# A change to a kernel

A Trainium2 kernel in Tile. Each change is traced through the code before it is run; then its result is given, and at the end why.

## The inputs

From the reference program:

~~~python
D_MODEL = 1024
BATCH = 1
SEQ = 1024
DEPTH = 1
DEC_BATCH = 8
DEC_SEQ = 1
PAST_LEN = 8192
PAGE_SIZE = 128
D_LRU = D_MODEL // 2
D_S5 = D_MODEL - D_LRU
D_MIX = D_LRU + D_S5
LRU_HEADS = 8
LRU_HEAD_DIM = D_LRU // LRU_HEADS
CONV_W = 4
LRU_C = 8.0
S5_GROUP = 16
S5_GROUPS = D_S5 // S5_GROUP
S5_STATE = 64
D_FF = int(math.ceil(8 * D_MODEL / 3 / 256)) * 256
EPS = 1e-6
DT_MIN = 1e-3
DT_MAX = 1e-1
kernel_name = 'hymba_rglru_s5_adaln_decode_step'
F32 = jnp.float32
_first_inputs = setup_inputs
_narrow_inputs = setup_inputs
~~~

## The kernel

This version passes the check below. Parts that the changes do not touch are left out, as marked.

~~~python
import math
from contextlib import ExitStack
import concourse.bass as bass
import concourse.tile as tile
from concourse import mybir
from concourse.masks import make_identity
from concourse._compat import with_exitstack
F32 = mybir.dt.float32
F32R = mybir.dt.float32r
I32 = mybir.dt.int32
AF = mybir.ActivationFunctionType
ALU = mybir.AluOpType
ENG = mybir.EngineType
PSUM = bass.MemoryType.PSUM
DRAM = bass.MemoryType.DRAM
P = 128
T = 1024
NS = 8
TT = T + NS
TX = TT + 10
NC = 3
CW = TT // NC
D = 1024
DK = D // P
FF = 2816
NFF = FF // P
GROUPS = (6, 6, 6, 4)
LAST = ((0, 388), (388, 388), (776, 256))
EPS = 1e-6
MAGIC = 1.5 * 2.0 ** 23
# ... lines 31 to 36 left out
PI_SAFE = 3.1415925
PACK = [
# ... lines 39 to 46 left out
PACK_W = _o
@with_exitstack
def body(ctx, tc, a, o):
    nc = tc.nc
    V, S, G, PE = nc.vector, nc.scalar, nc.gpsimd, nc.tensor
    ctx.enter_context(tc.manual_schedule(engines={ENG.PE}))
    cp = ctx.enter_context(tc.tile_pool(name="cp", bufs=1))
    wp = ctx.enter_context(tc.tile_pool(name="wp", bufs=2))
    fp = ctx.enter_context(tc.tile_pool(name="fp", bufs=24))
    pm = ctx.enter_context(tc.tile_pool(name="pm", bufs=5, space=PSUM))
    psm = ctx.enter_context(tc.tile_pool(name="psm", bufs=2, space=PSUM))
    pad = ctx.enter_context(tc.tile_pool(name="pad", bufs=1, space=PSUM))
    dr = ctx.enter_context(tc.tile_pool(name="dr", bufs=1, space=DRAM))
    def tt(out, x, y, op, e=None):
        (e or V).tensor_tensor(out=out, in0=x, in1=y, op=op)
    def mul(out, x, y, e=None):
        tt(out, x, y, ALU.mult, e)
    def add(out, x, y, e=None):
        tt(out, x, y, ALU.add, e)
    def sub(out, x, y, e=None):
        tt(out, x, y, ALU.subtract, e)
    def ts(out, x, s1, op0, s2=None, op1=None):
        if op1 is None:
            V.tensor_scalar(out=out, in0=x, scalar1=s1, scalar2=None, op0=op0)
        else:
            V.tensor_scalar(out=out, in0=x, scalar1=s1, scalar2=s2, op0=op0, op1=op1)
    def stt(out, x, s, op0, y, op1):
        V.scalar_tensor_tensor(out=out, in0=x, scalar=s, in1=y, op0=op0, op1=op1)
    def f(name, w=TX, dt=F32):
        return fp.tile([P, w], dt, tag="F", name=name, padded_shape=[P, TX])
    def small(name):
        return psm.tile([P, 512], F32, tag="sm", name=name)
    def split(hi, lo, src, e=None):
        S.activation(hi, src, AF.Copy)
        tt(lo, src, hi.bitcast(F32), ALU.subtract, e)
    ident = cp.tile([P, P], F32, name="ident")
    make_identity(nc, ident)
    ones = cp.tile([P, P], F32, name="ones")
    G.memset(ones, 1.0)
    epst = cp.tile([P, 1], F32, name="epst")
    G.memset(epst, EPS)
    hpit = cp.tile([P, 1], F32, name="hpit")
    G.memset(hpit, math.pi / 2)
    sct = cp.tile([P, DK, 32], F32, name="sct")
    G.memset(sct, 0.0)
    pk = cp.tile([P, PACK_W], F32, name="pk")
    ct = cp.tile([P, DK, 9], F32, name="ct")
    def par(name):
        s, w = PACK_AT[name]
        return pk[:, s:s + w]
    s5ctx = ExitStack()
    ad = s5ctx.enter_context(tc.tile_pool(name="ad", bufs=2))
    def load_raw(src, name, n=1024):
        wf = wp.tile([P, n], F32, tag="wf", bufs=2, name=f"wf_{name}")
        nc.sync.dma_start(out=wf, in_=src)
        return wf
    def split_w(wf, name, n=1024, pool=None, tags=("wh", "wl"), e=None):
        q = pool or wp
        wh = q.tile([P, n], F32R, tag=tags[0], name=f"wh_{name}")
        wl = q.tile([P, n], F32R, tag=tags[1], name=f"wl_{name}")
        split(wh, wl, wf, e)
        return wh, wl
    def load_w(src, name, n=1024, pool=None, tags=("wh", "wl"), e=None):
        return split_w(load_raw(src, name, n), name, n, pool, tags, e)
    def mm3(ps, w, x, first, last):
        (wh, wl), (xh, xl) = w, x
        PE.matmul(ps, lhsT=wh, rhs=xh, start=first, stop=False)
        PE.matmul(ps, lhsT=wh, rhs=xl, start=False, stop=False)
        PE.matmul(ps, lhsT=wl, rhs=xh, start=False, stop=last)
    def cols(pair, c):
        return tuple(t[:, c * CW:(c + 1) * CW] for t in pair)
    def wcols(pair, k):
        return tuple(t[:, k * P:(k + 1) * P] for t in pair)
    def acc_bank(name, w=CW):
        return pm.tile([P, 512], F32, tag="mm", name=name)[:, 0:w]
    def project(w, xin, nk, c, name, cut=True):
        b = acc_bank(f"{name}_{c}")
        for k in range(nk):
            mm3(b, wcols(w, k), cols(xin[k], c) if cut else xin[k], k == 0, k == nk - 1)
        return b
    hpool = []
    def h_(name, w=TT, dt=F32):
        return hpool[0].tile([P, w], dt, tag="H", name=name)
    def chunk(name, w=CW):
        return hpool[0].tile([P, w], F32, tag="C", bufs=8, name=name)
    def rstd_sums(ss, n, name, w=CW, alloc=None):
        k = -(-w // P)
        pc = small(f"pc_{name}")
        for i in range(k):
            s = min(i * P, w - P)
            for t in ss:
                PE.matmul(pc[:, i:i + 1], lhsT=t[:, s:s + P], rhs=ones[:, 0:1], start=t is ss[0], stop=t is ss[-1])
        r = cp.tile([P, 9], F32, tag="rstd", bufs=2, name=f"rs_{name}")
        S.activation(r[:, 0:k], pc[:, 0:k], AF.Sqrt, bias=epst, scale=1.0 / n)
        V.reciprocal(r[:, 0:k], r[:, 0:k])
        dgs = []
        for c in range(0, k, 3):
            m = min(3, k - c)
            dg = (alloc or chunk)(f"dg_{name}{c}", 3 * P).rearrange("p (a b) -> p a b", a=3)[:, 0:m]
            tt(dg, ident.unsqueeze(1).to_broadcast([P, m, P]), r[:, c:c + m].unsqueeze(2).to_broadcast([P, m, P]),
               ALU.mult)
            dgs.append(dg)
        return dgs
    def rstd_spread(dgs, name, dst, w=CW):
        k = -(-w // P)
        for c in range(0, k, 3):
            m = min(3, k - c)
            e = min(w, (c + m) * P) - c * P
            pb = small(f"pb_{name}{c}")
            for i in range(m):
                l = min(P, e - i * P)
                PE.matmul(pb[:, i * P:i * P + l], lhsT=ones, rhs=dgs[c // 3][:, i, P - l:], start=True, stop=True)
            S.activation(dst[:, c * P:c * P + e], pb[:, 0:e], AF.Copy)
    mod = cp.tile([P, 6, DK, 9], F32, name="mod")
    shf = cp.tile([P, DK, 10], F32, name="shf")
    G.memset(shf, 0.0)
    adab = par("ada_b").rearrange("p (a d) -> p a d", a=6)
    def ada_load(part, i, alloc):
        w = []
        for pc in range(2):
            wf = alloc(f"ad{part}_{i}_{pc}").rearrange("p (a b) -> p a b", a=4)
            nc.sync.dma_start(out=wf, in_=a["ada"][4 * part + i, :, 4 * pc:4 * pc + 4])
            w.append(wf)
        return w
    def ada_dot(w, name):
        pa = pad.tile([P, 512], F32, tag="pa", name=f"pa_{name}")
        for pc in range(2):
            for st in range(4):
                PE.matmul(pa[32 * st:32 * st + 32, 0:256], lhsT=sct[:, 4 * pc + st], rhs=w[pc][:, st],
                          start=pc == 0, stop=pc == 1, tile_position=(0, 32 * st))
        sb = ad.tile([P, 256], F32, tag="adas", bufs=1, name=f"adas_{name}")
        S.activation(sb, pa[:, 0:256], AF.Copy)
        return sb, pa[:, 256:288]
    def ada_sum(sb, pt):
        for i in range(2):
            PE.matmul(pt[:, i * 16:i * 16 + 9], lhsT=sb[:, i * P:(i + 1) * P], rhs=sel[:, 0:9], start=True, stop=True)
    def ada_out(sb, pt, part, i):
        ada_sum(sb, pt)
        d = slice(2 * i, 2 * i + 2)
        dst = mod[:, part, d] if part else shf[:, d, 0:9]
        tt(dst, pt[:, 0:32].rearrange("p (a b) -> p a b", a=2)[:, :, 0:9],
           adab[:, part, d].unsqueeze(2).to_broadcast([P, 2, 9]), ALU.add)
    opening = ExitStack()
    opening.enter_context(tc.manual_schedule(engines={ENG.SP, ENG.Activation, ENG.DVE, ENG.Pool}))
    sp = s5ctx.enter_context(tc.tile_pool(name="sp", bufs=1))
    ebctx = ExitStack()
    eb = ebctx.enter_context(tc.tile_pool(name="eb", bufs=1))
    xs, s_raw, w_raw, sh_raw = [], [], [], []
    def load_x(d):
        xs.append(f(f"x{d}"))
        nc.sync.dma_start(out=xs[d][:, 0:TT], in_=a["xt"][d])
    def load_scale(i):
        s_raw.append(ada_load(1, i, lambda n: f(n, 1024)))
    def load_shift(i):
        pool, tag, n = (ad, "ad", 2) if i in (0, 3) else (eb, "es", 3)
        sh_raw.append(ada_load(0, i, lambda name: pool.tile([P, 1024], F32, tag=tag, bufs=n, name=name)))
    def load_w01(m):
        w_raw.append(eb.tile([P, 1024], F32, tag="w01", bufs=2, name=f"w01_{m}"))
        nc.sync.dma_start(out=w_raw[m], in_=a["w_in"][m])
# ... lines 206 to 226 left out
    sel = cp.tile([P, 16], F32, name="sel")
    add(sel, ident[:, 0:16], ident[:, 32:48])
    add(sel, sel, ident[:, 64:80])
    add(sel, sel, ident[:, 96:112])
    A0, B0, B1, B2 = 24, 12, 20, 12
    tctx = ExitStack()
    tp = tctx.enter_context(tc.tile_pool(name="tp", bufs=10))
    tmpc = [0]
    def tmp(w, dt=F32):
        tmpc[0] += 1
        return (cp if w == 4 else tp).tile([P, w], dt, tag=f"tmp{w}", bufs=10 if w <= 16 else 4, name=f"tmp{w}_{tmpc[0]}")
# ... lines 238 to 260 left out
        t1, t2, t3, t4 = tmp(w), tmp(w), tmp(w), tmp(w)
# ... lines 262 to 275 left out
    dt_ = cp.tile([P, 16], F32, name="dt_")
    mag = cp.tile([P, 16], F32, name="mag")
    rot = cp.tile([P, 2, 8, 16], F32, name="rot")
    apw = cp.tile([P, 2, 16, 9], F32, name="apw")
    apr = cp.tile([P, 2, 16, 8], F32, name="apr")
    fr, fi = cp.tile([P, 16], F32, name="fr"), cp.tile([P, 16], F32, name="fi")
    mag8 = cp.tile([P, 16], F32, name="mag8")
    cl = cp.tile([P, 4], F32, name="cl")
    ncl = cp.tile([P, 4], F32, name="ncl")
    lr, li = par("lr"), par("li")
    rc, rs = rot[:, 0].rearrange("p k q -> p (k q)"), rot[:, 1].rearrange("p k q -> p (k q)")
    x1 = cp.tile([P, 16], F32, name="x1_")
# ... lines 288 to 318 left out
        S.activation(rc, ra, AF.Sin, bias=hpit, scale=-1.0)
# ... lines 320 to 324 left out
        n1, n2 = tmp(128), tmp(128)
# ... lines 326 to 386 left out
    def lru_decay_scale():
        lam = par("lam")
        l1, l2, z, s2, q = tmp(4), tmp(4), tmp(4), tmp(4), tmp(4)
        stt(l1, lam, -1.0, ALU.mult, lam, ALU.min)
        yield
        yield from acc_exp(z, l1, 4)
        ts(l2, z, 2.0, ALU.add)
        yield
        V.reciprocal(l2, l2)
        yield
        mul(z, z, l2)
        yield
        mul(s2, z, z)
        yield
        ts(q, s2, 1.0 / 19, ALU.mult)
        yield
        for k in (17, 15, 13, 11, 9, 7, 5, 3):
            stt(q, q, 1.0 / k, ALU.add, s2, ALU.mult)
            yield
        stt(q, q, 1.0, ALU.add, z, ALU.mult)
        yield
        ts(l1, lam, 0.0, ALU.min, 8.0, ALU.mult)
        yield
        stt(cl, q, -16.0, ALU.mult, l1, ALU.add)
        yield
        ts(ncl, cl, -1.0, ALU.mult)
        yield
    g1 = cp.tile([P, DK, 9], F32, name="g1")
    n1b = cp.tile([P, DK], F32, name="n1b")
    stt(n1b, adab[:, 1], 1.0, ALU.add, par("n1"), ALU.mult)
    bias = cp.tile([P, 12, 9], F32, name="bias")
    hn, sqs = [], []
    ORDER = (2, 0, 1)
    kk = CW // 8
    def in_cols(pair, c):
        return tuple(t[:, 2 * CW:TX] for t in pair) if c == 2 else cols(pair, c)
    def in_bank(name, c):
        return acc_bank(name, CW + 10 if c == 2 else CW)
    early = [(m, c) for m in range(2) for c in range(NC)]
    banks = {mc: (acc_bank if mc[0] == 0 or mc[1] < 2 else lambda n: small(n)[:, 0:CW])(f"u{mc[0]}_{mc[1]}")
             for mc in early}
    def pump(gens, n):
        for _ in range(n):
            for g in list(gens):
                if next(g, gens) is gens:
                    gens.remove(g)
            if not gens:
                break
    def scale_out(i, sb, pt):
        ada_sum(sb, pt)
        for j in range(2):
            d = 2 * i + j
            ts(g1[:, d], pt[:, 16 * j:16 * j + 9], par("n1")[:, d:d + 1], ALU.mult, n1b[:, d:d + 1], ALU.add)
    def stage(d):
        x = xs[d]
        hh, hl = f(f"hnh{d}", dt=F32R), f(f"hnl{d}", dt=F32R)
        hn.append((hh, hl))
        S.activation(hh[:, 0:T], x[:, 0:T], AF.Copy, scale=g1[:, d, 0:1])
        mul(x[:, TT:TT + 8], x[:, T:TT], g1[:, d, 1:9], G)
        mul(hh[:, T:TT], x[:, T:TT], g1[:, d, 1:9], G)
        sub(hl[:, T:TT], x[:, TT:TT + 8], hh[:, T:TT].bitcast(F32), G)
        stt(hl[:, 0:T], x[:, 0:T], g1[:, d, 0:1], ALU.mult, hh[:, 0:T].bitcast(F32), ALU.subtract)
    def t4(name):
        return sp.tile([P, 4, 144], F32, tag="t4", bufs=4, name=name)
    def square(d):
        sqs.append(f(f"sq1_{d}", TT))
        S.activation(sqs[d], xs[d][:, 0:TT], AF.Square)
    def add_square(d, e=None):
        add(sqs[0], sqs[0], sqs[d], e)
    def first(d, m, cs=range(NC)):
        for c in cs:
            mm3(banks[m, c], wcols(w01[m], d), cols(hn[d], c), d == 0, d == DK - 1)
    def in_proj(m, c, w):
        b = in_bank(f"in{m}_{c}", c)
        for k in range(DK):
            mm3(b, wcols(w, k), in_cols(hn[k], c), k == 0, k == DK - 1)
        return b
    ups = {}
    def up_view(m, c):
        n = min((c + 1) * kk, P) - c * kk
        return ups[m][:, 0:T].rearrange("p (j k) -> p k j", j=8)[:, c * kk:c * kk + n], 8 * n
    def kj(t):
        return t.rearrange("p (k j) -> p k j", j=8)
    def evac(m, c, b, plain=False):
        if m not in ups:
            ups[m] = f(f"up{m}", TT)
        v, n = up_view(m, c)
        if plain:
            S.activation(v, kj(b[:, 0:n]), AF.Copy)
            if n < CW:
                S.activation(ups[m][:, T:TT], b[:, n:CW], AF.Copy)
        else:
            rb = rb1[:, c * CW:(c + 1) * CW]
            mul(v, kj(b[:, 0:n]), kj(rb[:, 0:n]))
            if n < CW:
                mul(ups[m][:, T:TT], b[:, n:CW], rb[:, n:CW])
# ... lines 483 to 486 left out
    sb = ada_dot(s_raw[0], "s0")
# ... lines 488 to 495 left out
    sb = ada_dot(s_raw[1], "s1")
# ... lines 497 to 501 left out
    scr, scr2, scr3 = (cp.tile([P, 1], F32, name=f"scr{i}") for i in range(3))
    for i in range(1, 4):
# ... lines 504 to 513 left out
        if i < 3:
            sb = ada_dot(s_raw[i + 1], f"s{i + 1}")
        first(d, 0)
        square(d)
        if i < 3:
            scale_out(i + 1, *sb)
        square(d + 1)
        first(d, 1)
        first(d + 1, 0)
        first(d + 1, 1)
        if i < 3:
            pump(small_b, B0)
    add(sqs[6], sqs[6], sqs[5])
    add(sqs[6], sqs[6], sqs[7])
    add_square(6)
    split_in2 = split_w(w_in[2], "in2", pool=fp, tags=("F", "F"))
    load_shift(2)
    load_shift(3)
    rsb = dict(enumerate(sh_raw))
    rsb[0] = ada_dot(rsb[0], "h0")
    pc1 = small("pc1")
    for i in range(9):
        s = min(i * P, TT - P)
        PE.matmul(pc1[:, i:i + 1], lhsT=sqs[0][:, s:s + P], rhs=ones[:, 0:1], start=True, stop=True)
    pump(small_b, B2)
    bank20 = in_proj(2, 0, split_in2)
    rb1 = f("rb1", TT)
    r1 = cp.tile([P, 9], F32, tag="rstd", bufs=2, name="r1")
    for c in range(NC):
        evac(0, c, banks[0, c], True)
    S.activation(r1, pc1[:, 0:9], AF.Sqrt, bias=epst, scale=1.0 / D)
    V.reciprocal(r1, r1)
    dgs = []
    for c in range(NC):
        dg = t4(f"dg1_{c}").rearrange("p a b -> p (a b)")[:, 0:3 * P].rearrange("p (a b) -> p a b", a=3)
        tt(dg, ident.unsqueeze(1).to_broadcast([P, 3, P]), r1[:, 3 * c:3 * c + 3].unsqueeze(2).to_broadcast([P, 3, P]),
           ALU.mult)
        dgs.append(dg)
    for c in range(NC):
        pb = (small if c == 2 else lambda n: acc_bank(n, 512))(f"pb1_{c}")
        e = min(TT, 3 * (c + 1) * P) - 3 * c * P
        for i in range(3):
            l = min(P, e - i * P)
            PE.matmul(pb[:, i * P:i * P + l], lhsT=ones, rhs=dgs[c][:, i, P - l:], start=True, stop=True)
        S.activation(rb1[:, 3 * c * P:3 * c * P + e], pb[:, 0:e], AF.Copy)
    for c in range(NC):
        evac(1, c, banks[1, c])
    v, _ = ups[0][:, 0:T].rearrange("p (j k) -> p k j", j=8), 0
    mul(v, v, kj(rb1[:, 0:T]))
    mul(ups[0][:, T:TT], ups[0][:, T:TT], rb1[:, T:TT])
    pump(small_b, 999)
    tctx.close()
    nop = [S.activation(scr, epst, AF.Copy), V.tensor_copy(scr2, epst), G.memset(scr3, 0.0)]
    opening.close()
    after = ExitStack()
    for ins in nop:
        after.enter_context(tc.issue_after(ins.ins))
    def take_bias(m, b):
        ts(bias[:, m], b[:, 0:9], 0.0, ALU.add)
    def first_bias():
        pb = small("pbias")
        for m in range(2):
            for k in range(DK):
                PE.matmul(pb[:, 16 * m:16 * m + 9], lhsT=w_raw[m][:, k * P:(k + 1) * P], rhs=shf[:, k, 0:9],
                          start=k == 0, stop=k == DK - 1)
        for m in range(2):
            take_bias(m, pb[:, 16 * m:16 * m + 9])
    def shift_cols(i):
        for d in (2 * i, 2 * i + 1):
            hh, hl = hn[d]
            S.activation(hh[:, TT:TX], shf[:, d], AF.Copy)
            sub(hl[:, TT:TX], shf[:, d], hh[:, TT:TX].bitcast(F32), G)
    def up_done(m):
        up = ups[m]
        S.activation(up[:, 0:T], up[:, 0:T], AF.Identity, bias=bias[:, m, 0:1])
        add(up[:, T:TT], up[:, T:TT], bias[:, m, 1:9], G)
        s5_in(m, up)
    def in_out(m, c, b, dst):
        cc = slice(c * CW, (c + 1) * CW)
        mul(dst[:, cc], b[:, 0:CW], rb1[:, cc])
        if c == 2:
            take_bias(m, b[:, CW:CW + 9])
            add(dst[:, T:TT], dst[:, T:TT], bias[:, m, 1:9], G)
    sp2 = []
    sq = [{} for _ in range(4)]
    etb = sp.tile([P, 2, 16, 16], F32, name="etb")
    eta = sp.tile([P, 2, 16, 8], F32, name="eta")
    def tpl(name):
        return sp.tile([P, 4, P], F32, tag="tpl", bufs=2, name=name)
# ... lines 603 to 619 left out
    fin = sp.tile([P, 2, 16, 9], F32, name="fin")
# ... lines 621 to 631 left out
    yd = [dr.tile([8, P, P], F32, name=f"yd{i}") for i in range(4)]
    ysd = [dr.tile([P, 8], F32, name=f"ysd{i}") for i in range(4)]
    def s5_in_tables(f_):
        q0 = 4 * f_
        bc_ = sp.tile([P, 2, 2, 4, 16], F32, tag="bc", bufs=1, name=f"bc{f_}")
        nc.sync.dma_start(out=bc_, in_=a["s5bc"][f_])
        br, bi = bc_[:, 0, 0], bc_[:, 0, 1]
        bb = sp.tile([P, 2, 4, 16], F32, tag="bb", bufs=1, name=f"bb{f_}")
        bst = sp.tile([P, 8, 32], F32, tag="bst", bufs=1, name=f"bst{f_}")
# ... lines 641 to 643 left out
        w = [sp.tile([P, 4, 16], F32, tag="bw", bufs=2, name=f"bw{i}_{f_}") for i in range(2)]
# ... lines 645 to 654 left out
        pb = sp.tile([P, 4, 2, 8, 16], F32, tag="pbr", bufs=1, name=f"pb{f_}")
# ... lines 656 to 666 left out
        sq[f_].update(bc=bc_, pb=pb, bst=bst)
    def s5_out_tables(f_):
# ... lines 669 to 680 left out
        ost = sp.tile([P, 8, 144], F32, tag="ost", bufs=1, name=f"ost{f_}")
# ... lines 682 to 686 left out
        sq[f_].update(ost=ost)
    def s5_rot(f_):
        q0 = 4 * f_
        et = sp.tile([P, 2, 4, P], F32, tag="et", bufs=1, name=f"et{f_}")
        ev = et.rearrange("p r q (a b) -> p r q a b", b=16)
        A = [eta[:, i, q0:q0 + 4].unsqueeze(3).to_broadcast([P, 4, 8, 16]) for i in range(2)]
        B = [etb[:, i, q0:q0 + 4].unsqueeze(2).to_broadcast([P, 4, 8, 16]) for i in range(2)]
# ... lines 694 to 701 left out
    def s5_turn(f_):
        pb = sq[f_]["pb"]
        pt_ = sp.tile([P, 4, 2, 2, 64], F32, tag="pst", bufs=1, name=f"pst{f_}")
# ... lines 705 to 714 left out
    def s5_toeplitz(f_):
        bst, ost = sq[f_]["bst"], sq[f_]["ost"]
# ... lines 717 to 721 left out
        kt = sp2[0].tile([P, 2, P], F32, tag="kt", bufs=1, name=f"kt{f_}")
# ... lines 723 to 725 left out
        kd = dr.tile([2, 4, 16, P], F32, name=f"kd{f_}")
        for st in range(4):
            nc.sync.dma_start(out=kd[:, st].rearrange("a c k -> c a k"), in_=kt[32 * st:32 * st + 16])
        tm = sp2[0].tile([P, 8, P], F32, tag="tm", bufs=1, name=f"tm{f_}")
# ... lines 730 to 734 left out
    def s5_in(f_, up):
        ud = dr.tile([8, P, P], F32, name=f"ud{f_}")
        usd = dr.tile([P, 8], F32, name=f"usd{f_}")
        nc.sync.dma_start(out=ud.rearrange("j p k -> p j k"), in_=up[:, 0:T].rearrange("p (j k) -> p j k", j=8))
        nc.sync.dma_start(out=usd, in_=up[:, T:TT])
        u = sp2[0].tile([P, 8, 144], F32, tag="u", bufs=2, name=f"u{f_}")
        G.memset(u[:, :, 0:8], 0.0)
        G.memset(u[:, :, 136:144], 0.0)
        nc.sync.dma_start(out=u[:, :, 8:136], in_=ud.rearrange("j (c g) k -> (j c) g k", g=8))
        nc.sync.dma_start(out=u[112:128, :, 0:8], in_=usd.rearrange("(c g) b -> c g b", g=8))
        nc.sync.dma_start(out=u[0:16, :, 136:144], in_=usd.rearrange("(c g) b -> c g b", g=8))
        sq[f_]["u"] = u
    def s5_drive(f_, half):
        pr = sq[f_]
        if half == 0:
            pr["vt"] = sp2[0].tile([P, 2, 4, 136], F32, tag="vt", bufs=1, name=f"vt{f_}")
# ... lines 751 to 762 left out
    def s5_state(f_):
        q0, pr = 4 * f_, sq[f_]
        vt, et = pr["vt"], pr["et"]
# ... lines 766 to 784 left out
        xt_ = sp2[0].tile([P, 8, 136], F32, tag="xt", bufs=1, name=f"xt{f_}")
# ... lines 786 to 795 left out
    def s5_out(f_, half):
        pr = sq[f_]
        if half == 0:
            pr["yg"] = sp2[0].tile([P, 8, 136], F32, tag="yg", bufs=1, name=f"yg{f_}")
# ... lines 800 to 813 left out
    def s5_end():
        nc.sync.dma_start(out=o["o_s5"], in_=fin)
    def gy_load(f_):
        gy = h_(f"gy{f_}")
        nc.sync.dma_start(out=gy[:, 0:T].rearrange("p (j k) -> p j k", j=8), in_=yd[f_].rearrange("j p k -> p j k"))
        nc.sync.dma_start(out=gy[:, T:TT], in_=ysd[f_])
        gh, gl_ = h_(f"gyh{f_}", dt=F32R), h_(f"gyl{f_}", dt=F32R)
        gv = gy[:, 0:T].rearrange("p (j k) -> p k j", j=8)
        hv = gh[:, 0:T].rearrange("p (k j) -> p k j", j=8)
        lv = gl_[:, 0:T].rearrange("p (k j) -> p k j", j=8)
        S.activation(hv, gv, AF.Copy)
        tt(lv, gv, hv.bitcast(F32), ALU.subtract)
        split(gh[:, T:TT], gl_[:, T:TT], gy[:, T:TT])
        return gh, gl_
    def u_out(m, c, b):
        evac(m, c, b)
        if c == 2:
            take_bias(m, b[:, CW:CW + 9])
        if (m, c) in ((3, 1), (3, 2)):
            up_done(m - (c == 1))
    lxs, xc, gt = {}, {}, {}
    ol = cp.tile([P, 4, 36], F32, name="ol")
# ... lines 836 to 854 left out
    def gt_out(m, c, b):
        if c == 2:
            gt[m] = f(f"gt{m}", TT) if m < 3 else h_(f"gt{m}")
        t = gt[m]
        in_out(8 + m, c, b, t)
        if c == 2:
            S.activation(t[:, T:TT], t[:, T:TT], AF.Gelu_apprx_tanh)
        if c == 1:
            S.activation(t[:, 0:T], t[:, 0:T], AF.Gelu_apprx_tanh, bias=bias[:, 8 + m, 0:1])
    rest = [(p, i) for p in (0, 2, 4, 3, 5) for i in range(4)]
    def rest_load(j):
        rsb[j] = ada_load(*rest[j], lambda n: ad.tile([P, 1024], F32, tag="ad", bufs=2, name=n))
    def rest_dot(j):
        rsb[j] = ada_dot(rsb[j], "r%d_%d" % rest[j])
    def rest_out(j):
        p, i = rest[j]
        ada_out(*rsb[j], p, i)
        if p == 0:
            shift_cols(i)
    R0, R1, I0, I1 = 3, 1.25, 4, 5
    CLOSE = 27
    before = {}
    def at(i, fn, *args):
        before.setdefault(i, []).append((fn, args))
    SEQ = [(2, 0), (2, 1), (3, 0), (2, 2), (3, 1), (3, 2)] + [(m, c) for m in range(4, 12) for c in ORDER]
    def first_done():
        first_bias()
        ebctx.close()
        sp2.append(s5ctx.enter_context(tc.tile_pool(name="sp2", bufs=1)))
        up_done(0)
        up_done(1)
    for j in range(4):
        at((0, 2, 3, 3)[j], rest_out, j)
        if j < 3:
            at((1, 2, 3)[j], rest_dot, j + 1)
    at(3, first_done)
    at(4, pump, [lru_decay_scale()], 99)
    for j in range(4, 20):
        i = int(R0 + R1 * (j - 4))
        at(i, rest_load, j)
        at(i + 2, rest_dot, j)
        at(i + 3, rest_out, j)
    for f_ in range(4):
        i0 = int(I0 + I1 * f_)
        at(max(0, i0 - 4), s5_in_tables, f_)
        at(max(0, i0 - 1), s5_out_tables, f_)
        at(max(0, i0 - 1), s5_rot, f_)
# ... lines 902 to 908 left out
    for i, (m, c) in enumerate(SEQ):
        for fn, args in before.get(i, []):
            fn(*args)
        if i == CLOSE:
            s5_end()
            s5ctx.close()
            hp = ctx.enter_context(tc.tile_pool(name="hp", bufs=15))
            hpool.append(hp)
            gy = [gy_load(f_) for f_ in range(4)]
        if (m, c) == (11, 2):
            wabf = wp.tile([P, 2, 4, P], F32, tag="wf", bufs=2, name="wabf")
# ... lines 920 to 943 left out
    wabh = wp.tile([P, 2, 4, P], F32R, tag="wh", name="wabh")
    wabl = wp.tile([P, 2, 4, P], F32R, tag="wl", name="wabl")
# ... lines 946 to 948 left out
    def lru_gates(m):
        xh, xl = xcs[m]
        pair = []
        for nm, wi_, bias_ in (("r", 0, par("ba")), ("i", 1, par("bx"))):
            t = f(f"{nm}{m}", TT)
            for c in range(NC):
                b = acc_bank(f"{nm}{m}_{c}")
                mm3(b, (wabh[:, wi_, m], wabl[:, wi_, m]), cols((xh, xl), c), True, True)
                S.activation(t[:, c * CW:(c + 1) * CW], b, AF.Sigmoid, bias=bias_[:, m:m + 1])
            pair.append(t)
        gates.append(pair)
    def lru_exp(m):
        r, i = gates[m]
        mul(i, i, xc[m], G)
        als.append(f(f"al{m}", TT))
        S.activation(als[m], r, AF.Exp, scale=cl[:, m:m + 1])
    def lru_tanh(m):
        r, i = gates[m]
        S.activation(r, r, AF.Tanh, scale=ncl[:, m:m + 1])
        asq = f(f"asq{m}", TT)
        mul(asq, als[m], als[m])
        stt(r, asq, 1.0, ALU.add, r, ALU.mult)
    def lru_scan(m):
        r, i = gates[m]
        S.activation(r, r, AF.Sqrt)
        mul(i, i, r)
        mul(r[:, T:TT], als[m][:, T:TT], l0[:, m])
        add(r[:, T:TT], r[:, T:TT], i[:, T:TT])
        V.tensor_tensor_scan(out=r[:, 0:T], data0=als[m][:, 0:T], data1=i[:, 0:T], initial=0.0,
                             op0=ALU.mult, op1=ALU.add)
        G.tensor_copy(ol[:, m, 3:12], r[:, T - 1:TT])
        mul(gt[m], r, gt[m])
    def glu(m, w, c):
        if c == 0:
            s5o.append(h_(f"s5o{m}"))
        t = s5o[m]
        bb = project(tuple(x[:, 0:512] for x in w), gy, 4, c, f"zb{m}")
        ba = project(tuple(x[:, 512:1024] for x in w), gy, 4, c, f"za{m}")
        cc = slice(c * CW, (c + 1) * CW)
        S.activation(t[:, cc], bb, AF.Sigmoid)
        mul(t[:, cc], ba, t[:, cc])
# ... lines 990 to 998 left out
    def half_part(h, tiles, m, lo=0, hi=TT):
        nm, cc, x = h["name"], slice(lo, hi), tiles[m]
        if m == len(h["hh"]):
            h["hh"].append(f(f"h{nm}{m}", TT, F32R))
            h["hl"].append(h["low"](f"hl{nm}{m}", TT, F32R))
            h["sq"].append(f(f"sq{nm}{m}", TT))
        hh, sq, g = h["hh"][m], h["sq"][m], h["gain"][:, m:m + 1]
        S.activation(sq[:, cc], x[:, cc], AF.Square)
        S.activation(hh[:, cc], x[:, cc], AF.Copy, scale=g)
        stt(h["hl"][m][:, cc], x[:, cc], g, ALU.mult, hh[:, cc].bitcast(F32), ALU.subtract)
        if m:
            add(h["sq"][0][:, cc], h["sq"][0][:, cc], sq[:, cc])
    def half_rb(r, name, al):
        rb = al(f"rb_{name}", TT)
        rstd_spread(r, name, rb, TT)
        grb = cp.tile([P, DK, 8], F32, tag="grb", bufs=2, name=f"grb_{name}")
        mul(grb, mod[:, 2, :, 1:9], rb[:, T:TT].unsqueeze(1).to_broadcast([P, DK, 8]), G)
        return rb, grb
    def out_add(x, b, rbs, m, c):
        rb, grb = rbs
        s = c * CW
        n = min(CW, T - s)
        t = chunk(f"oa{m}_{c}_{dst_id[0]}")
        dst_id[0] += 1
        stt(t[:, 0:n], b[:, 0:n], mod[:, 2, m, 0:1], ALU.mult, rb[:, s:s + n], ALU.mult)
        if n < CW:
            mul(t[:, n:CW], b[:, n:CW], grb[:, m])
        add(x[:, s:s + CW], x[:, s:s + CW], t, G)
    def gated_add(dst, b, part, m, s, w=CW):
        n = min(w, T - s)
        stt(dst[:, s:s + n], b[:, 0:n], mod[:, part, m, 0:1], ALU.mult, dst[:, s:s + n], ALU.add)
        if n < w:
            t = cp.tile([P, 8], F32, tag="gs", bufs=4, name=f"gs{part}_{m}_{dst_id[0]}")
            dst_id[0] += 1
            mul(t, b[:, n:w], mod[:, part, m, 1:9])
            add(dst[:, T:TT], t, dst[:, T:TT])
    dst_id = [0]
    hs5 = dict(name="s", gain=par("gs"), low=h_, hh=[], hl=[], sq=[])
    hlr = dict(name="l", gain=par("gl"), low=f, hh=[], hl=[], sq=[])
# ... lines 1038 to 1057 left out
    for mp in range(4):
# ... lines 1059 to 1061 left out
        for i in range(2):
# ... lines 1063 to 1068 left out
            for c in range(NC):
                bs.append(project(wm, mg, 4, c, f"os{m}"))
                if m == 1 and c == 1:
                    rbs = half_rb(r, "s", f)
                    for c_ in range(NC):
                        out_add(x32[0], held[c_], rbs, 0, c_)
            if m == 0:
                held = bs
                r = rstd_sums((hs5["sq"][0],), 512, "s", TT)
            else:
                for c in range(NC):
                    out_add(x, bs[c], rbs, m, c)
        if mp == 0:
            for m in range(4):
                lru_scan(m)
            nc.sync.dma_start(out=o["o_lru"], in_=ol)
            ordered.close()
        half_part(hlr, lru, mp)
        wos.append(load_w(a["w_out"][0, mp], f"ol{mp}", pool=hp, tags=("H", "H"), e=G))
        if mp == 3:
            r = rstd_sums((hlr["sq"][0],), 512, "l", TT)
    mg = list(zip(hlr["hh"], hlr["hl"]))
    g2n = cp.tile([P, DK, 9], F32, name="g2n")
    for d in range(DK):
# ... lines 1093 to 1095 left out
    def piece(c, i):
        k = 16 * c + i
        if k % 3 == 0:
            hold.append((h_ if k // 3 in (9, 10) else f)(f"h2_{k // 3}", TT, F32R))
        return hold[k // 3][:, (k % 3) * CW:(k % 3 + 1) * CW]
    def norm2(c, d, rb):
        cc = slice(c * CW, (c + 1) * CW)
        n = min(CW, T - c * CW)
        t = chunk(f"hnt{c}_{d}")
        mul(t, x32[d][:, cc], rb, G if d % 2 else V)
        if n < CW:
            mul(t[:, n:CW], t[:, n:CW], g2n[:, d, 1:9])
            add(t[:, n:CW], t[:, n:CW], mod[:, 3, d, 1:9])
        S.activation(t[:, 0:n], t[:, 0:n], AF.Identity, scale=g2n[:, d, 0:1], bias=mod[:, 3, d, 0:1])
        hi, lo = piece(c, 2 * d), piece(c, 2 * d + 1)
        hn2.setdefault(c, []).append((hi, lo))
        S.activation(hi, t, AF.Copy)
        return lambda: sub(lo, t, hi.bitcast(F32))
    def norm2_rb(c):
        rb = chunk(f"rbc{c}")
        rstd_spread(sums[c], f"n2_{c}", rb, CW)
        return rb
    def gather(ssc, c, m):
        cc = slice(c * CW, (c + 1) * CW)
        if m == 0:
            S.activation(ssc, x32[m][:, cc], AF.Square)
            return lambda: None
        q = chunk(f"sqc{c}_{m}")
        S.activation(q, x32[m][:, cc], AF.Square)
        return lambda: add(ssc, ssc, q)
    sums, todo, later = {}, [], []
    for c in range(NC):
        ssc = chunk(f"ssc{c}")
        bs = []
        for m in range(DK):
            w = tuple(t[:, 512 * (m % 2):512 * (m % 2 + 1)] for t in wos[m // 2])
            bs.append(project(w, mg, 4, c, f"ol{m}"))
            if c == 0 and m == 0:
                continue
            if c == 0 and m == 1:
                rbs = half_rb(r, "l", h_)
            now = []
            for i in ((0, 1) if c == 0 and m == 1 else (m,)):
                out_add(x32[i], bs[i], rbs, i, c)
                now.append(gather(ssc, c, i))
            if todo:
                now.append(norm2(*todo.pop(0)))
            for fn in later:
                fn()
            later = now
            if c > 0 and m == 2:
                sums[c - 1] = rstd_sums((sums[c - 1],), D, f"n2_{c - 1}")
            if c > 0 and m == 4:
                rb = norm2_rb(c - 1)
                todo = [(c - 1, d, rb) for d in range(DK)]
        sums[c] = ssc
    for args in todo:
        later.append(norm2(*args))
    for fn in later:
        fn()
    def ff_w(ff, **at_):
        return load_w(a["w_gu"][ff, 0], f"g{ff}", **at_), load_w(a["w_gu"][ff, 1], f"u{ff}", **at_)
    def ff_in(ff, w, c, pair):
        bg = project(w[0], hn2[c], DK, c, f"fg{ff}", cut=False)
        bu = project(w[1], hn2[c], DK, c, f"fu{ff}", cut=False)
        cc = slice(c * CW, (c + 1) * CW)
        h = chunk(f"h{ff}_{c}")
        S.activation(h, bg, AF.Silu)
        mul(h, bu, h)
        split(pair[0][:, cc], pair[1][:, cc], h)
    def ff_pair(ff):
        return h_(f"hh{ff}", dt=F32R), h_(f"hl{ff}", dt=F32R)
    ff = 0
    for gi, ng in enumerate(GROUPS[:-1]):
        hs_ = []
        if gi == 0:
            ws = [ff_w(0), ff_w(1, pool=hp, tags=("H", "H"))]
            hs_ = [ff_pair(0), ff_pair(1)]
            ff_in(0, ws[0], 0, hs_[0])
            sums[2] = rstd_sums((sums[2],), D, "n2_2")
            ff_in(0, ws[0], 1, hs_[0])
            rb = norm2_rb(2)
            for fn in [norm2(2, d, rb) for d in range(DK)]:
                fn()
            for f_, c in ((1, 0), (1, 1), (0, 2), (1, 2)):
                ff_in(f_, ws[f_], c, hs_[f_])
            ff = 2
        while len(hs_) < ng:
            w = ff_w(ff)
            hs_.append(ff_pair(ff))
            for c in range(NC):
                ff_in(ff, w, c, hs_[-1])
            ff += 1
# ... lines 1189 to 1194 left out
    for i in range(ng):
        w = ff_w(ff)
        hs_.append(ff_pair(ff))
        for c in range(NC):
            ff_in(ff, w, c, hs_[-1])
        ff += 1
    ws = []
    for mp in range(4):
        pool, tag = (hp, "H") if mp < 2 else (fp, "F")
        w = load_w(a[f"w_dn{gi}"][mp], f"dn{gi}_{mp}", pool=pool, tags=(tag, tag))
        ws += [tuple(t[:, 0:512] for t in w), tuple(t[:, 512:1024] for t in w)]
    def final(c, r):
        s, n = LAST[c]
        cc = slice(s, s + n)
        rb = f(f"rbf{c}", n)
        rstd_spread(r, f"nf_{c}", rb, n)
        for m in range(DK):
            mul(x32[m][:, cc], x32[m][:, cc], rb[:, 0:n], G if m % 3 == 2 or c < 2 and m % 3 == 0 else V)
            nc.sync.dma_start(out=o["y"][m, :, cc], in_=x32[m][:, cc])
    for c, (s, n) in enumerate(LAST):
        cc = slice(s, s + n)
        ssc = f(f"ssf{c}", n)
        for m in range(DK):
            b = acc_bank(f"dn{gi}_{m}_{c}", n)
            for k in range(ng):
                mm3(b, wcols(ws[m], k), tuple(t[:, cc] for t in hs_[k]), k == 0, k == ng - 1)
            gated_add(x32[m], b, 5, m, s, n)
            if m == 0:
                S.activation(ssc, x32[m][:, cc], AF.Square)
            else:
                q = f(f"sqf{c}_{m}", n)
                S.activation(q, x32[m][:, cc], AF.Square)
                if m < DK - 1:
                    add(ssc, ssc, q)
            S.activation(x32[m][:, cc], x32[m][:, cc], AF.Copy, scale=par("nf")[:, m:m + 1])
            if c > 0 and m == 1:
                r = rstd_sums(sums, D, f"nf_{c - 1}", LAST[c - 1][1])
            if c > 0 and m == 3:
                final(c - 1, r)
        sums = (ssc, q)
    final(2, rstd_sums(sums, D, "nf_2", n))
_OUT = {"y": (DK, P, TT), "o_lru": (P, 4, 36), "o_s5": (P, 2, 16, 9)}
def layout(inputs):
    import numpy as np
    g = {k: np.asarray(v) for k, v in inputs.items()}
    c_ = np.ascontiguousarray
    r = {}
    x = np.concatenate([g["x_prompt"][0], g["x_sample"][:, 0]], 0)
    r["xt"] = c_(x.T).reshape(DK, P, TT)
    cc = np.concatenate([g["c_prompt"], g["c_sample"]], 0)
    r["ct"] = c_(cc.T.reshape(DK, P, 9).transpose(1, 0, 2))
    aw = g["ada_w"][0].reshape(DK, P, 6, D)
    r["ada"] = c_(aw.reshape(DK, P, 24, 256).transpose(2, 1, 0, 3))
    def feat(v, lead=()):
        n = v.shape[-1] // P
        v = v.reshape(v.shape[:-1] + (n, P))
        return np.moveaxis(v, -1, 0).reshape(P, -1)
    def pairs(v):
        v = v.reshape((16, 2, 64) + v.shape[2:])
        return np.moveaxis(v, 0, 2).reshape((P, 16) + v.shape[3:])
    dk = np.zeros((4, 32, 8), np.float32)
    dk[:, :16] = g["s5_d"][0].reshape(8, 4, 16).transpose(1, 2, 0)
    hr, hi = (g[k][0].transpose(1, 2, 0) for k in ("state_s5_re", "state_s5_im"))
    parts = {
        "ada_b": feat(g["ada_b"][0]), "n1": feat(g["norm1_g"][0]), "n2": feat(g["norm2_g"][0]),
        "nf": feat(g["final_norm_g"]), "cw": feat(g["conv_w"][0]), "cb": feat(g["conv_b"][0]),
        "ba": feat(g["lru_ba"][0]), "bx": feat(g["lru_bx"][0]), "lam": feat(g["lru_lambda"][0]),
        "gl": feat(g["g_lru_out"][0]), "gs": feat(g["g_s5_out"][0]),
        "lr": pairs(g["s5_lambda_re"][0]), "li": pairs(g["s5_lambda_im"][0]),
        "ldt": pairs(np.repeat(g["s5_log_dt"][0][:, None], 64, 1)), "dk": dk.reshape(P, 8),
        "cst": g["state_conv"][0].reshape(NS, 3, 4, P).transpose(3, 2, 1, 0).reshape(P, 96),
        "l0": g["state_lru"][0].reshape(NS, 4, P).transpose(2, 1, 0).reshape(P, 32),
        "h0r": pairs(hr).reshape(P, 128), "h0i": pairs(hi).reshape(P, 128),
    }
    r["pack"] = c_(np.concatenate([parts[n] for n, _ in PACK], 1))
    b = np.stack([pairs(g["s5_b_re"][0]), pairs(g["s5_b_im"][0])], 1)
    c = np.stack([pairs(g[k][0].transpose(0, 2, 1)) for k in ("s5_c_re", "s5_c_im")], 1)
    bc = np.stack([b, c], 1).reshape(P, 2, 2, 4, 4, 16)
    r["s5bc"] = c_(bc.transpose(3, 0, 1, 2, 4, 5))
    r["h0s"] = c_(np.concatenate([hr.transpose(1, 0, 2), hi.transpose(1, 0, 2)], 0))
    wi = g["w_in"][0]
    u = wi[:, 1024:].reshape(D, 4, 8, 16).transpose(0, 1, 3, 2).reshape(D, 512)
    wi = np.concatenate([u, wi[:, :1024]], 1)
    r["w_in"] = c_(wi.reshape(DK, P, 12, P).transpose(2, 1, 0, 3)).reshape(12, P, 1024)
    for n, k in (("wa", "lru_wa"), ("wx", "lru_wx")):
        r[n] = c_(g[k][0].reshape(4, 2, 64, 64).transpose(1, 2, 0, 3))
    wg = g["s5_w_glu"][0].reshape(4, 8, 16, 2, 4, P).transpose(4, 2, 1, 3, 0, 5)
    r["w_glu"] = c_(wg[:, :, :, ::-1]).reshape(4, P, 1024)
    wo = g["w_out"][0].reshape(2, 4, P, 4, 2, P).transpose(0, 3, 2, 4, 1, 5)
    r["w_out"] = c_(wo).reshape(2, 4, P, 1024)
    gu = np.stack([g["ffn_w_gate"][0], g["ffn_w_up"][0]], 0).reshape(2, DK, P, NFF, P)
    r["w_gu"] = c_(gu.transpose(3, 0, 2, 1, 4)).reshape(NFF, 2, P, 1024)
    dn = g["ffn_w_down"][0].reshape(NFF, P, DK, P)
    k0 = 0
    for i, n in enumerate(GROUPS):
        w = dn[k0:k0 + n]
        if i < len(GROUPS) - 1:
            r[f"w_dn{i}"] = c_(w.transpose(2, 1, 0, 3)).reshape(DK, P, n * P)
        else:
            r[f"w_dn{i}"] = c_(w.reshape(n, P, 4, 2, P).transpose(2, 1, 3, 0, 4)).reshape(4, P, 2 * n * P)
        k0 += n
    return r
# ... lines 1297 to 1302 left out
    def chan(v):
        return v.transpose(2, 1, 0).reshape(v.shape[2], 512)
# ... lines 1305 to 1312 left out
def kernel(**inputs):
    import concourse.bacc as _bacc
    from concourse.bass_utils import run_bass_kernel_spmd as _run
    arrays = layout(inputs)
    nc = _bacc.Bacc("TRN2", target_bir_lowering=False, num_devices=1)
    a = {k: nc.dram_tensor(k, v.shape, mybir.dt.from_np(v.dtype), kind="ExternalInput").ap() for k, v in arrays.items()}
    o = {k: nc.dram_tensor(k, s, F32, kind="ExternalOutput").ap() for k, s in _OUT.items()}
    with tile.TileContext(nc, schedule_with_timeline_sim=True) as tc:
        body(tc, a, o)
    r = _run(nc, [arrays], core_ids=[0])
    return unlayout(r.results[0])
~~~

## The check

Each version is built for the chip and then run in the instruction-level simulator with its race detector on. The run must end, and the outputs must be finite and agree with the reference within bounds. A version can fail by a data race, a semaphore race, a deadlock, NaN or inf, wrong values, a read of memory that it has not written, or a refusal by the build. The simulator fills memory that was never written with NaN and refuses most reads of bytes that still belong to an earlier tile. Tile gives a tile its slot at its first write; tiles of one tag take their slots in the order in which the code first writes them, while other ready work may be reordered; a deadlock over slots is found when the kernel is built.

## Change 1, to the kernel above

~~~diff
--- before.py
+++ after.py
@@ -129,34 +129,16 @@
         return hpool[0].tile([P, w], dt, tag="H", name=name)
     def chunk(name, w=CW):
         return hpool[0].tile([P, w], F32, tag="C", bufs=8, name=name)
-    def rstd_sums(ss, n, name, w=CW, alloc=None):
-        k = -(-w // P)
-        pc = small(f"pc_{name}")
-        for i in range(k):
-            s = min(i * P, w - P)
+    def rstd(ss, n, name, dst, w=CW, banks=None):
+        k = -(-w // 512)
+        w = w // k
+        for c in range(k):
+            cc = slice(c * w, (c + 1) * w)
+            b = (banks or (small, small, lambda n: pad.tile([P, 512], F32, tag="pa", name=n)))[c](f"pr_{name}_{c}")
             for t in ss:
-                PE.matmul(pc[:, i:i + 1], lhsT=t[:, s:s + P], rhs=ones[:, 0:1], start=t is ss[0], stop=t is ss[-1])
-        r = cp.tile([P, 9], F32, tag="rstd", bufs=2, name=f"rs_{name}")
-        S.activation(r[:, 0:k], pc[:, 0:k], AF.Sqrt, bias=epst, scale=1.0 / n)
-        V.reciprocal(r[:, 0:k], r[:, 0:k])
-        dgs = []
-        for c in range(0, k, 3):
-            m = min(3, k - c)
-            dg = (alloc or chunk)(f"dg_{name}{c}", 3 * P).rearrange("p (a b) -> p a b", a=3)[:, 0:m]
-            tt(dg, ident.unsqueeze(1).to_broadcast([P, m, P]), r[:, c:c + m].unsqueeze(2).to_broadcast([P, m, P]),
-               ALU.mult)
-            dgs.append(dg)
-        return dgs
-    def rstd_spread(dgs, name, dst, w=CW):
-        k = -(-w // P)
-        for c in range(0, k, 3):
-            m = min(3, k - c)
-            e = min(w, (c + m) * P) - c * P
-            pb = small(f"pb_{name}{c}")
-            for i in range(m):
-                l = min(P, e - i * P)
-                PE.matmul(pb[:, i * P:i * P + l], lhsT=ones, rhs=dgs[c // 3][:, i, P - l:], start=True, stop=True)
-            S.activation(dst[:, c * P:c * P + e], pb[:, 0:e], AF.Copy)
+                PE.matmul(b[:, 0:w], lhsT=ones, rhs=t[:, cc], start=t is ss[0], stop=t is ss[-1])
+            S.activation(dst[:, cc], b[:, 0:w], AF.Sqrt, bias=epst, scale=1.0 / n)
+            V.reciprocal(dst[:, cc], dst[:, cc])
     mod = cp.tile([P, 6, DK, 9], F32, name="mod")
     shf = cp.tile([P, DK, 10], F32, name="shf")
     G.memset(shf, 0.0)
@@ -198,8 +180,10 @@
     def load_scale(i):
         s_raw.append(ada_load(1, i, lambda n: f(n, 1024)))
     def load_shift(i):
-        pool, tag, n = (ad, "ad", 2) if i in (0, 3) else (eb, "es", 3)
-        sh_raw.append(ada_load(0, i, lambda name: pool.tile([P, 1024], F32, tag=tag, bufs=n, name=name)))
+        at_ = {0: (ad, [P, 1024], "ad", 2), 1: (eb, [P, 1024], "es", 2), 2: (fp, [P, 1024], "F", 24), 3: (ad, [P, 1024], "ad", 2)}
+        pool, shape, tag, n = at_[i]
+        kw = dict(padded_shape=[P, TX]) if pool is fp else {}
+        sh_raw.append(ada_load(0, i, lambda name: pool.tile(shape, F32, tag=tag, bufs=n, name=name, **kw)))
     def load_w01(m):
         w_raw.append(eb.tile([P, 1024], F32, tag="w01", bufs=2, name=f"w01_{m}"))
         nc.sync.dma_start(out=w_raw[m], in_=a["w_in"][m])
@@ -228,7 +212,7 @@
     add(sel, ident[:, 0:16], ident[:, 32:48])
     add(sel, sel, ident[:, 64:80])
     add(sel, sel, ident[:, 96:112])
-    A0, B0, B1, B2 = 24, 12, 20, 12
+    A0, B0, B1, B2, M2 = 24, 12, 20, 12, 3
     tctx = ExitStack()
     tp = tctx.enter_context(tc.tile_pool(name="tp", bufs=10))
     tmpc = [0]
@@ -520,42 +504,27 @@
         square(d + 1)
         first(d, 1)
         first(d + 1, 0)
-        first(d + 1, 1)
+        if i < 3:
+            first(d + 1, 1)
         if i < 3:
             pump(small_b, B0)
     add(sqs[6], sqs[6], sqs[5])
     add(sqs[6], sqs[6], sqs[7])
     add_square(6)
     split_in2 = split_w(w_in[2], "in2", pool=fp, tags=("F", "F"))
+    for c in range(NC):
+        evac(0, c, banks[0, c], True)
     load_shift(2)
+    sb = ada_dot(sh_raw[0], "h0")
+    first(7, 1)
+    ada_out(*sb, 0, 0)
     load_shift(3)
     rsb = dict(enumerate(sh_raw))
-    rsb[0] = ada_dot(rsb[0], "h0")
-    pc1 = small("pc1")
-    for i in range(9):
-        s = min(i * P, TT - P)
-        PE.matmul(pc1[:, i:i + 1], lhsT=sqs[0][:, s:s + P], rhs=ones[:, 0:1], start=True, stop=True)
+    rb1 = f("rb1", TT)
     pump(small_b, B2)
+    rstd((sqs[0],), D, "n1", rb1, TT, [lambda n: acc_bank(n, 512)] * NC)
     bank20 = in_proj(2, 0, split_in2)
-    rb1 = f("rb1", TT)
-    r1 = cp.tile([P, 9], F32, tag="rstd", bufs=2, name="r1")
-    for c in range(NC):
-        evac(0, c, banks[0, c], True)
-    S.activation(r1, pc1[:, 0:9], AF.Sqrt, bias=epst, scale=1.0 / D)
-    V.reciprocal(r1, r1)
-    dgs = []
-    for c in range(NC):
-        dg = t4(f"dg1_{c}").rearrange("p a b -> p (a b)")[:, 0:3 * P].rearrange("p (a b) -> p a b", a=3)
-        tt(dg, ident.unsqueeze(1).to_broadcast([P, 3, P]), r1[:, 3 * c:3 * c + 3].unsqueeze(2).to_broadcast([P, 3, P]),
-           ALU.mult)
-        dgs.append(dg)
-    for c in range(NC):
-        pb = (small if c == 2 else lambda n: acc_bank(n, 512))(f"pb1_{c}")
-        e = min(TT, 3 * (c + 1) * P) - 3 * c * P
-        for i in range(3):
-            l = min(P, e - i * P)
-            PE.matmul(pb[:, i * P:i * P + l], lhsT=ones, rhs=dgs[c][:, i, P - l:], start=True, stop=True)
-        S.activation(rb1[:, 3 * c * P:3 * c * P + e], pb[:, 0:e], AF.Copy)
+    rsb[1] = ada_dot(sh_raw[1], "h1")
     for c in range(NC):
         evac(1, c, banks[1, c])
     v, _ = ups[0][:, 0:T].rearrange("p (j k) -> p k j", j=8), 0
@@ -869,7 +838,7 @@
     def rest_out(j):
         p, i = rest[j]
         ada_out(*rsb[j], p, i)
-        if p == 0:
+        if p == 0 and j > 0:
             shift_cols(i)
     R0, R1, I0, I1 = 3, 1.25, 4, 5
     CLOSE = 27
@@ -884,9 +853,12 @@
         up_done(0)
         up_done(1)
     for j in range(4):
-        at((0, 2, 3, 3)[j], rest_out, j)
-        if j < 3:
-            at((1, 2, 3)[j], rest_dot, j + 1)
+        if j:
+            at((0, 1, 2, 3)[j], rest_out, j)
+        else:
+            at(0, shift_cols, 0)
+        if j < 2:
+            at(1 + j, rest_dot, j + 2)
     at(3, first_done)
     at(4, pump, [lru_decay_scale()], 99)
     for j in range(4, 20):
@@ -1008,9 +980,7 @@
         stt(h["hl"][m][:, cc], x[:, cc], g, ALU.mult, hh[:, cc].bitcast(F32), ALU.subtract)
         if m:
             add(h["sq"][0][:, cc], h["sq"][0][:, cc], sq[:, cc])
-    def half_rb(r, name, al):
-        rb = al(f"rb_{name}", TT)
-        rstd_spread(r, name, rb, TT)
+    def half_rb(rb, name):
         grb = cp.tile([P, DK, 8], F32, tag="grb", bufs=2, name=f"grb_{name}")
         mul(grb, mod[:, 2, :, 1:9], rb[:, T:TT].unsqueeze(1).to_broadcast([P, DK, 8]), G)
         return rb, grb
@@ -1069,12 +1039,13 @@
             for c in range(NC):
                 bs.append(project(wm, mg, 4, c, f"os{m}"))
                 if m == 1 and c == 1:
-                    rbs = half_rb(r, "s", f)
+                    rbs = half_rb(r, "s")
                     for c_ in range(NC):
                         out_add(x32[0], held[c_], rbs, 0, c_)
             if m == 0:
                 held = bs
-                r = rstd_sums((hs5["sq"][0],), 512, "s", TT)
+                r = f("rb_s", TT)
+                rstd((hs5["sq"][0],), 512, "s", r, TT)
             else:
                 for c in range(NC):
                     out_add(x, bs[c], rbs, m, c)
@@ -1086,7 +1057,8 @@
         half_part(hlr, lru, mp)
         wos.append(load_w(a["w_out"][0, mp], f"ol{mp}", pool=hp, tags=("H", "H"), e=G))
         if mp == 3:
-            r = rstd_sums((hlr["sq"][0],), 512, "l", TT)
+            r = h_("rb_l")
+            rstd((hlr["sq"][0],), 512, "l", r, TT)
     mg = list(zip(hlr["hh"], hlr["hl"]))
     g2n = cp.tile([P, DK, 9], F32, name="g2n")
     for d in range(DK):
@@ -1113,7 +1085,7 @@
         return lambda: sub(lo, t, hi.bitcast(F32))
     def norm2_rb(c):
         rb = chunk(f"rbc{c}")
-        rstd_spread(sums[c], f"n2_{c}", rb, CW)
+        rstd((sums[c],), D, f"n2_{c}", rb)
         return rb
     def gather(ssc, c, m):
         cc = slice(c * CW, (c + 1) * CW)
@@ -1133,7 +1105,7 @@
             if c == 0 and m == 0:
                 continue
             if c == 0 and m == 1:
-                rbs = half_rb(r, "l", h_)
+                rbs = half_rb(r, "l")
             now = []
             for i in ((0, 1) if c == 0 and m == 1 else (m,)):
                 out_add(x32[i], bs[i], rbs, i, c)
@@ -1144,9 +1116,8 @@
                 fn()
             later = now
             if c > 0 and m == 2:
-                sums[c - 1] = rstd_sums((sums[c - 1],), D, f"n2_{c - 1}")
-            if c > 0 and m == 4:
                 rb = norm2_rb(c - 1)
+            if c > 0 and m == M2:
                 todo = [(c - 1, d, rb) for d in range(DK)]
         sums[c] = ssc
     for args in todo:
@@ -1172,9 +1143,8 @@
             ws = [ff_w(0), ff_w(1, pool=hp, tags=("H", "H"))]
             hs_ = [ff_pair(0), ff_pair(1)]
             ff_in(0, ws[0], 0, hs_[0])
-            sums[2] = rstd_sums((sums[2],), D, "n2_2")
+            rb = norm2_rb(2)
             ff_in(0, ws[0], 1, hs_[0])
-            rb = norm2_rb(2)
             for fn in [norm2(2, d, rb) for d in range(DK)]:
                 fn()
             for f_, c in ((1, 0), (1, 1), (0, 2), (1, 2)):
@@ -1203,11 +1173,9 @@
         pool, tag = (hp, "H") if mp < 2 else (fp, "F")
         w = load_w(a[f"w_dn{gi}"][mp], f"dn{gi}_{mp}", pool=pool, tags=(tag, tag))
         ws += [tuple(t[:, 0:512] for t in w), tuple(t[:, 512:1024] for t in w)]
-    def final(c, r):
+    def final(c, rb):
         s, n = LAST[c]
         cc = slice(s, s + n)
-        rb = f(f"rbf{c}", n)
-        rstd_spread(r, f"nf_{c}", rb, n)
         for m in range(DK):
             mul(x32[m][:, cc], x32[m][:, cc], rb[:, 0:n], G if m % 3 == 2 or c < 2 and m % 3 == 0 else V)
             nc.sync.dma_start(out=o["y"][m, :, cc], in_=x32[m][:, cc])
@@ -1228,11 +1196,14 @@
                     add(ssc, ssc, q)
             S.activation(x32[m][:, cc], x32[m][:, cc], AF.Copy, scale=par("nf")[:, m:m + 1])
             if c > 0 and m == 1:
-                r = rstd_sums(sums, D, f"nf_{c - 1}", LAST[c - 1][1])
+                r = f(f"rbf{c - 1}", LAST[c - 1][1])
+                rstd(sums, D, f"nf_{c - 1}", r, LAST[c - 1][1])
             if c > 0 and m == 3:
                 final(c - 1, r)
         sums = (ssc, q)
-    final(2, rstd_sums(sums, D, "nf_2", n))
+    r = f("rbf2", n)
+    rstd(sums, D, "nf_2", r, n)
+    final(2, r)
 _OUT = {"y": (DK, P, TT), "o_lru": (P, 4, 36), "o_s5": (P, 2, 16, 9)}
 def layout(inputs):
     import numpy as np
~~~

### Trace

**1. Hunks in order.**
- `rstd_sums`/`rstd_spread` become `rstd`: an all-ones matmul per slice into tags "sm", "sm", "pa" (or supplied banks), then ACT Sqrt and DVE reciprocal into `dst`.
- `load_shift`: shift 1 goes to tag "es" (2 bufs), shift 2 to tag "F", shifts 0 and 3 stay in "ad".
- `M2 = 3` is added.
- Opening tail: `first(7, 1)` is delayed, bank evacuations 0 move up, the "h0" dot and its output move into the opening, the norm uses three "mm" banks, and an "h1" dot follows `bank20`.
- `rest_out` skips `shift_cols` for `j == 0`.
- The hook loop for `rest_out`/`rest_dot` over `j` in 0..3 is rewritten.
- `half_rb`, `norm2_rb`, `final` and their callers take the spread row directly.

**2. Shapes in `rstd`.** For `w=TT=1032`, `k = -(-1032 // 512) = 3` and `w // k = 344`; 3·344 = 1032, so no column is lost. For 344, 388 and 256, `k = 1`. Each output has at most 388 fp32 columns, inside one 512-column bank, as the Trainium skill's PSUM page requires. `lhsT=ones` sums all partitions and broadcasts the sum to 128 rows, so `dst` is written on every partition. Sqrt reads PSUM on ACT into SBUF, and the reciprocal works in SBUF; both are legal. `start`/`stop` follow the first and last member of `ss`, which covers the two-tile `sums` of the final norm. Shapes close.

**3. PSUM "mm" slots in the opening.** Does the norm find banks? The early banks hold u0_0..u0_2 and u1_0, u1_1: 5 of 5, with u1_2 in "sm". `evac(0, c, banks[0, c], True)` now stands after the loop, and `first(d + 1, 0)` with `d + 1 = 7` still ran in the last trip, so those banks are complete. Three slots come free. `lambda n: acc_bank(n, 512)` takes three. `bank20` is a sixth live name, but it can take the slot of pr_n1_0 once its Sqrt has read it; that Sqrt is already written before `bank20` and needs nothing later from PE. This closes.

The delayed `first(7, 1)` still precedes `evac(1, c, banks[1, c])`, and its `stop` belongs to `d == DK - 1`. Bank group 1 is finished before it is read.

**4. "F" slots, 24.** Do the two shift-2 tiles overfill the tag? After the squares are folded: hn 16, sqs[0] 1, in2 halves 2, up0 1, shift 2 two, rb1 1, making 23. The norm's matmuls release sqs[0] before up1 is written, so up1 again gives 23. up2 at SEQ 0 gives 24. up3 at SEQ 2 then needs a release; shift 2 is read by `rest_dot(2)`, hooked at 1, and in2 by (2,2) at SEQ 3. The count depends on `rest_dot(2)` having run, which leads to step 6.

**5. "pa" in the opening, one buffer.** The pool is `pad`, `bufs=1`. `ada_dot` makes a new "pa" tile and returns `pa[:, 256:288]` as the place that `ada_sum` later writes by PE and `ada_out` reads by DVE. So a tile stays live until its own `ada_out`.
- "h0": `sb = ada_dot(sh_raw[0], "h0")`, then `first(7, 1)`, then `ada_out(*sb, 0, 0)`. It is drained before the next dot.
- "h1": `rsb[1] = ada_dot(sh_raw[1], "h1")` after `bank20`. Its output is not written in the opening; it is left to `rest_out(1)`.

In the opening itself this is consistent: one "pa" tile is live at its end, pa_h1.

`rest_out(0)` is no longer called. Its work is `ada_out(*sb, 0, 0)`, and `at(0, shift_cols, 0)` supplies the rest, so shf columns for d = 0, 1 are written before use.

**6. Hooks, run by hand.** `at` appends to a list per index, and the SEQ loop calls the list in that order.
- j = 0: `at(0, shift_cols, 0)`; then `j < 2`, so `at(1, rest_dot, 2)`.
- j = 1: `at(1, rest_out, 1)`; then `at(2, rest_dot, 3)`.
- j = 2: `at(2, rest_out, 2)`; no dot.
- j = 3: `at(3, rest_out, 3)`.

So `before[1]` begins `rest_dot(2)`, `rest_out(1)`, and `before[2]` begins `rest_dot(3)`, `rest_out(2)`. The left-out lines 902 to 908 come after these appends; through `at` they can only add behind.

Can `rest_dot(2)` start while pa_h1 is live? Its first matmul, `PE.matmul(pa[32 * st:32 * st + 32, 0:256], ...)`, is the first write of tile pa_r0_2 and needs the single "pa" slot. That slot is released only after every access of pa_h1. The outstanding accesses are `ada_sum`'s matmuls `PE.matmul(pt[:, i * 16:i * 16 + 9], ...)` and the DVE add in `ada_out`, both issued by `rest_out(1)`, written after `rest_dot(2)`.

**7. Could the scheduler take `rest_out(1)` first?** The body opens with `ctx.enter_context(tc.manual_schedule(engines={ENG.PE}))`, entered on `ctx` and not closed by `opening.close()`. PE therefore keeps its written order through the SEQ loop. The dot's matmul waits for the slot; the sums that would free it stand behind that matmul on the same queue. No other engine can write those sums. The cycle is: pa_r0_2 first write → release of pa_h1 → `ada_sum` for h1 → PE order → pa_r0_2 first write.

**8. Contrast with the old order.** The old list for index 2 got `rest_out(1)` before `rest_dot(2)`, because both were appended in the same trip with the output first; index 3 likewise got out 2, dot 3, out 3. The untouched j ≥ 4 loop also drains first: j = 4 puts `rest_out` at 6, j = 5 then puts `rest_dot` at 6 behind it. Only the rewritten loop puts a dot ahead of the pending output. At index 2 the same reversal recurs with pa_r0_2 and `rest_dot(3)`.

The evacuation buffer "adas" has `bufs=1` too: pa_r0_2's `S.activation(sb, ...)` would also need adas_h1 released, and that tile is read by the same delayed `ada_sum`. It is a second wait on the same late instructions.

**9. Remaining places.** `rstd`'s third default bank for the "s" norm takes "pa"; the last `rest_out` falls at `int(3 + 1.25 * 15) + 3 = 24`, before that phase, so it adds no new cycle. `norm2_rb` now runs at m = 2 and is used from M2 = 3; the sums chunk is complete by then, since `later` runs ahead of it in that trip. `final(c - 1, r)` at m = 3 uses `r` made at m = 1, a full row. The interiors of s5_drive and s5_out are left out and do not bear on the "pa" cycle.

**10. Forecast.** The arithmetic, banks and "F" counts close. The fault is the hook order at SEQ 1: with one "pa" slot and PE in written order, the dot for shift 2 waits on a release that lies behind it on its own queue. This holds on every schedule and would be found when slots are assigned in the build, before any value is computed. The expected first failure is a deadlock.

Verdict before the run: it deadlocks (chance of passing: 3 in 100).

### Result

The version deadlocked.

~~~text
DeadlockException: Deadlock detected!
Tile ad2_0_0_958 (needed by I-959, InstDMACopy from kernel.py::150) is waiting for a slot of tag 'ad' of pool 'ad' (bufs=2); all of that tag's slots are held by ad0_3_0_606, ad0_3_1_608.
Tile pa_r0_2_815 (needed by I-816, InstMatmult from kernel.py::157) is waiting for a slot of tag 'pa' of pool 'pad' (bufs=1); all of that tag's slots are held by pa_h1_664.
Tile wf_in7_1788 (needed by I-1789, InstDMACopy from kernel.py::101) is waiting for a slot of tag 'wf' of pool 'wp' (bufs=2); all of that tag's slots are held by wf_in5_1308, wf_in6_1498.
Tile wh_in5_1310 (needed by I-1312, InstActivation from kernel.py::80) is waiting for a slot of tag 'wh' of pool 'wp' (bufs=2); all of that tag's slots are held by wh_in3_809, wh_in4_1196.
Tile bc2_1601 (needed by I-1602, InstDMACopy from kernel.py::606) is waiting for a slot of tag 'bc' of pool 'sp' (bufs=1); all of that tag's slots are held by bc1_1168.
Tile bst1_1171 (needed by I-1172, InstMemset from kernel.py::610) is waiting for a slot of tag 'bst' of pool 'sp' (bufs=1); all of that tag's slots are held by bst0_786.
Tile pb1_1185 (needed by I-1188, InstTensorTensor from kernel.py::61) is waiting for a slot of tag 'pbr' of pool 'sp' (bufs=1); all of that tag's slots are held by pb0_800.
Tile et1_1429 (needed by I-1432, InstTensorTensor from kernel.py::61) is waiting for a slot of tag 'et' of pool 'sp' (bufs=1); all of that tag's slots are held by et0_975.
Tile ew0_1_1430 (needed by I-1433, InstTensorTensor from kernel.py::61) is waiting for a slot of tag 'tpl' of pool 'sp' (bufs=2); all of that tag's slots are held by pw0_1_1186, pw1_1_1187.
If the tiles on a line above must be live at the same time, raise bufs= for their tag or give some of them another tag.
  line 1291, in kernel: with tile.TileContext(nc, schedule_with_timeline_sim=True) as tc:
~~~

## Trying a fix

Steps 6 and 7 found this fault: pa_r0_2_815 is the tile of rest_dot(2), and pa_h1_664 keeps the single "pa" slot until rest_out(1), queued behind it. Step 8's reversal at index 2 needs the same cure; both dots must follow the pending outputs.

~~~diff
--- before.py
+++ after.py
@@ -858,6 +858,6 @@
         else:
             at(0, shift_cols, 0)
-        if j < 2:
-            at(1 + j, rest_dot, j + 2)
+        if 0 < j < 3:
+            at(j, rest_dot, j + 1)
     at(3, first_done)
     at(4, pump, [lru_decay_scale()], 99)
~~~

Index 1 now runs output 1 then dot 2, index 2 output 2 then dot 3, and index 3 output 3 before first_done, so each "pa" and "adas" tile is drained first. The dots keep their indices, so the two shift-2 tiles still leave tag "F" before up3. The risk is a second fault in later phases: rb_s and rb_l now take slots earlier, and rbc0 and rbc1 overlap among eight chunks. That is unproven but looks moderate. Chance of passing: 84 in 100.

The patched version passed the check.

The pass confirms that with each dot behind the pending output the build and the check go through; it does not test index 1 apart from index 2, and the patched version was not run on a chip. The patch cures the fault for the check. It gives up no part of the change and no overlap that a legal order had, since both dots keep their indices, and the printed code shows no other place to mend.

## Why change 1 failed

The rule comes from the code: with `bufs=1`, the call that drains a "pa" tile has to precede the call that first writes the next one, because `tc.manual_schedule(engines={ENG.PE})` keeps both on PE in written order. Before the change, the loop appended each output ahead of the next dot in the same trip. Output 0 and dot 1 also stood at different indices, but at indices 2 and 3 the append order alone put the output before the dot.

The other lines of the message are likely downstream of the stuck PE queue.

On a chip. The build stops while the instructions are being ordered, so no program exists and nothing reaches a chip.

The trace in hindsight. Steps 5 to 7 decided it, and the passing run of the patched version bears them out.

Step 9 is loose in two places. "since `later` runs ahead of it in that trip" is true of the order but is not the reason that the sums are complete: at m = 2, `later` holds chunk c's own addition from m = 1, while the last addition of chunk c - 1 ran at m = 0. "used from M2 = 3" is imprecise: `todo` is filled at the end of trip 3 and first popped at m = 4. Neither touches the verdict. Step 1 is wrong that the "h0" dot moves into the opening: it already stood before `opening.close()`, so it only moves up there, and only its output moves in. This does not touch the verdict either.

Step 8's second wait, on "adas", is not listed in the message; the order in the patched version removes it too. Step 9 set aside left-out interiors, and the verdict did not rest on them.

To carry over. When a hook schedule is rewritten around a PSUM tag with one buffer and PE in written order, list each index's calls in append order and check that the call draining the held tile comes before the call that first writes the next one.
